# A change to a kernel

A Trainium2 kernel in raw Bass. Each change is traced through the code before it is run; then its result is given, and at the end why.

## The inputs

From the reference program:

~~~python
D_MODEL = 4096
BATCH = 1
SEQ = 256
DEPTH = 2
HEAD_DIM = 128
GRID_W = 64
Q_BLOCK = 128
NORM_EPS = 1e-6
NEG_INF = -1e30
A_HEADS = 16
A_KV_HEADS = 4
ROPE_THETA = 10000.0
B_HEADS = 16
NA_ROWS_MAX = 8
NA_COLS = 16
C_HEADS = 32
C_KV_HEADS = 8
C_WINDOW = 128
A_Q = A_HEADS * HEAD_DIM
A_KV = A_KV_HEADS * HEAD_DIM
B_W = B_HEADS * HEAD_DIM
AB_WIDTH = A_Q + B_W
AB_IN = A_Q + 2 * A_KV + 3 * B_W + AB_WIDTH
C_Q = C_HEADS * HEAD_DIM
C_KV = C_KV_HEADS * HEAD_DIM
C_IN = C_Q + 2 * C_KV + C_Q
N_EVEN = (DEPTH + 1) // 2
N_ODD = DEPTH // 2
kernel_name = "hybrid_gqa_natten_swa_gated_encoder"
_drawn_inputs = setup_inputs
def setup_inputs(seed: int = 0) -> dict:
    key = jax.random.key(seed)
    ks = jax.random.split(key, 12)
    f32 = jnp.float32
    x = jax.random.normal(ks[0], (BATCH, SEQ, D_MODEL), f32)
    norm_w = 1.0 + 0.02 * jax.random.normal(ks[1], (DEPTH, D_MODEL), f32)
    w_in_ab = jax.random.normal(ks[2], (N_EVEN, D_MODEL, AB_IN), f32) * D_MODEL ** -0.5
    w_out_ab = jax.random.normal(ks[3], (N_EVEN, AB_WIDTH, D_MODEL), f32) * AB_WIDTH ** -0.5
    q_norm_a = 1.0 + 0.02 * jax.random.normal(ks[4], (N_EVEN, HEAD_DIM), f32)
    k_norm_a = 1.0 + 0.02 * jax.random.normal(ks[5], (N_EVEN, HEAD_DIM), f32)
    rpb_b = 0.1 * jax.random.normal(ks[6], (N_EVEN, B_HEADS, 2 * NA_ROWS_MAX - 1, 2 * NA_COLS - 1), f32)
    w_in_c = jax.random.normal(ks[7], (N_ODD, D_MODEL, C_IN), f32) * D_MODEL ** -0.5
    w_out_c = jax.random.normal(ks[8], (N_ODD, C_Q, D_MODEL), f32) * C_Q ** -0.5
    sink_c = 0.5 * jax.random.normal(ks[9], (N_ODD, C_HEADS), f32)
    final_norm_w = 1.0 + 0.02 * jax.random.normal(ks[10], (D_MODEL,), f32)
    return {"x": x, "norm_w": norm_w, "w_in_ab": w_in_ab, "w_out_ab": w_out_ab,
            "q_norm_a": q_norm_a, "k_norm_a": k_norm_a, "rpb_b": rpb_b,
            "w_in_c": w_in_c, "w_out_c": w_out_c, "sink_c": sink_c,
            "final_norm_w": final_norm_w}
def setup_inputs(seed=0):
    import zlib
    import numpy as np
    out = dict(_drawn_inputs(seed))
    spreads = {}
    factors = {'norm_w': 8.0,
     'q_norm_a': 8.0,
     'k_norm_a': 8.0,
     'rpb_b': 7.11,
     'sink_c': 5.417,
     'final_norm_w': 2.852}
    for name, (base, spread) in spreads.items():
        noise = np.random.default_rng([zlib.crc32(name.encode()), seed]).standard_normal(out[name].shape)
        drawn = base * np.exp(spread * noise) if base else spread * noise
        out[name] = __import__('jax').numpy.asarray(drawn.astype(out[name].dtype))
    for name, factor in factors.items():
        out[name] = (out[name] * factor).astype(out[name].dtype)
    return out
~~~

## The kernel

This version passes the check below. Parts that the changes do not touch are left out, as marked.

~~~python
from contextlib import ExitStack
import numpy as np
import concourse.bass as bass
from concourse import mybir
ALU = mybir.AluOpType
ACT = mybir.ActivationFunctionType
AX_X = mybir.AxisListType.X
F32 = mybir.dt.float32
F32R = mybir.dt.float32r
P = 128
SEQ = 256
TT = SEQ // P
DM = 4096
KC = DM // P
HD = 128
GRP = 512
HB = GRP // HD
# ... lines 18 to 23 left out
A_HEADS, A_KV_HEADS, B_HEADS, C_HEADS, C_KV_HEADS = 16, 4, 16, 32, 8
# ... lines 25 to 29 left out
B_Q = A_V + A_KV_HEADS * HD
B_K = B_Q + B_HEADS * HD
B_V = B_K + B_HEADS * HD
AB_GATE = B_V + B_HEADS * HD
# ... lines 34 to 37 left out
NB = KC
LATE = 2
EARLY = KC // 2 - LATE
BLOCKS = ([(0, c) for c in range(EARLY)] + [(1, c) for c in range(EARLY)]
          + [(0, EARLY + c) for c in range(LATE)] + [(1, EARLY + c) for c in range(LATE)])
IN_TURN = [(g, c) for g in range(2) for c in range(KC // 2)]
STARTING = ([(g, c) for c in range(4) for g in range(2)] + [(g, c) for g in range(2) for c in range(4, EARLY)]
            + [(g, EARLY + c) for g in range(2) for c in range(LATE)])
RING = 4
# ... lines 47 to 69 stand in the diff
SQUARES_AT = range(14, 30, 2)
TABLES_AT = range(18, 26)
SPINS = 9
QB = 32
NQ = P // QB
# ... lines 75 to 81 stand in the diff
HEAD_STEP = 1
HEAD_GAP = 6
BIAS_AT = range(4, 28, HEAD_GAP)
TO_PROBS, TO_TURN, TO_FETCH, TO_HI, TO_PT, TO_PV, TO_Y, TO_REST = 1, 2, 4, 6, 7, 7, 8, 9
OUT_PIECES = ((0, GRP), (GRP, 2 * GRP), (2 * GRP, 4 * GRP), (4 * GRP, 6 * GRP), (6 * GRP, DM))
END = NB - RING
# ... lines 88 to 91 left out
class Pair:
    def __init__(self, w, cols, out, side, before, batch=None, x_batch=None, v=None, quads=None,
                 heads=0, heads_step=0, combine=(), spare=None):
        self.w, self.cols, self.out, self.side, self.before = w, cols, out, side, before
        self.batch0, self.x_batch0, self.v0 = batch, x_batch, v
        self.turns = BOTH_TURNS if side in ("qk", "h") else ()
        if side in ("k_norm", "k"):
            self.turns += (K_NORM_TURN if side == "k_norm" else K_TURN,)
        if out == "qg":
            self.turns += (A_TURN if w == "in_ab" else C_TURN,)
        self.x_uses = len(self.turns)
        self.second_uses = sum(turn[0] for turn in self.turns)
        self.blocks = IN_TURN if out in ("qg", "vg") else STARTING if before is None else BLOCKS
        self.quads, self.combine, self.spare = {}, combine, spare or out
# ... lines 106 to 111 stand in the diff
            start = next((q for q in self.quads if q <= b < q + QUAD), None)
            self.op.append(op)
            self.ring_op.append(op if start is None else op + 2 * (b - start))
            if start is None:
                self.freed.append(op + 1)
                op += 1
            else:
# ... lines 119 to 128 stand in the diff
                return k, q, b - q
        return None
    def at(self, i):
        self.i = i
        self.n = self.n0 + self.n_step * i
        self.o = self.o0 + self.o_step * i
        self.quad_n = self.quad0 + self.quad_step * i
        self.folds = self.folds0 + self.folds_step * i
        self.pair_w = self.pair_w0 + self.pair_w_step * i
        self.heads = self.heads0 + self.heads_step * i
# ... lines 139 to 146 left out
def plan():
    g = GRP
    out_cols = lambda p0: ((2 * g * p0, 2 * g), (2 * g * p0 + g, 2 * g))
    a = lambda j: ((A_Q + g * j, g), (AB_GATE + g * j, g))
    qk = lambda j: ((B_Q + g * j, g), (B_K + g * j, g))
    vg = lambda j: ((B_V + g * j, g), (AB_GATE + A_HEADS * HD + g * j, g))
    c = lambda j: ((C_Q + g * j, g), (C_GATE + g * j, g))
    kvc = lambda j: ((C_K + g * j, g), (C_V + g * j, g))
    loops = [
        (1, [Pair("in_ab", ((A_K, 0), (A_V, 0)), "kv", "none", None)]),
# ... lines 157 to 185 stand in the diff
        for k, p in enumerate(pairs):
            p.n0, p.n_step, p.x00, p.x_step = n + k, len(pairs), at_x, x_step
            p.last = False
            p.o0, p.o_step = at_op, sum(q.op[NB] for q in pairs)
            p.quad0, p.quad_step = at_quad, sum(len(q.quads) for q in pairs)
            p.folds0, p.folds_step = at_fold, sum(FOLDS for q in pairs if q.quads)
            at_op += p.op[NB]
# ... lines 193 to 198 stand in the diff
            p.second00, p.second_step = at_second, second_step
            at_second += p.second_uses
        n += rounds * len(pairs)
        ops += rounds * pairs[0].o_step
        quads += rounds * pairs[0].quad_step
        folds += rounds * pairs[0].folds_step
        x += rounds * x_step
        second += rounds * second_step
# ... lines 207 to 249 left out
def build(nc, x, x_cols, w_in_ab, w_out_ab, w_in_c, w_out_c, norm_cols, q_norm, k_norm, final_w, bias_b, sinks,
# ... lines 251 to 258 left out
    with ExitStack() as ctx:
# ... lines 260 to 263 left out
        def place(name, shape, dt, at=None):
            size = int(np.prod(shape[1:])) * 4
            where = top[0] if at is None else at
            if at is None:
                top[0] += (size + 31) // 32 * 32
                assert top[0] <= base + arena_bytes - 32, (name, top[0] - base)
            return nc.alloc_sbuf_tensor_at(name, shape, dt, offset=where), where
        h_hi, h_at = place("h_hi", [P, KC, SEQ], F32R)
        h_lo, h_lo_at = place("h_lo", [P, KC, SEQ], F32R)
        y_hi, y_at = place("y_hi", [P, KC, SEQ], F32R)
        y_lo, y_lo_at = place("y_lo", [P, KC, SEQ], F32R)
        raw, _ = place("raw", [P, RING, 2, GRP], F32)
        w_hi, _ = place("w_hi", [P, RING, 2, GRP], F32R)
        w_lo, _ = place("w_lo", [P, RING, 2, GRP], F32R)
        za, _ = place("za", [P, TT, GRP], F32)
        zb, _ = place("zb", [P, TT, GRP], F32)
# ... lines 280 to 285 left out
        pick_hi, _ = place("pick_hi", [P, TT, HD], F32R)
        pick_lo, _ = place("pick_lo", [P, TT, HD], F32R)
# ... lines 288 to 292 left out
        norm_w, _ = place("norm_w", [P, 2, KC], F32)
        sink, _ = place("sink", [P, C_HEADS], F32)
        neg_sink, _ = place("neg_sink", [P, C_HEADS], F32)
        slope, _ = place("slope", [P, C_HEADS], F32)
        sq_cols, _ = place("sq_cols", [P, TT, 8], F32)
        sq_sum, _ = place("sq_sum", [P, TT], F32)
        sq_part, _ = place("sq_part", [P, TT], F32)
        var, _ = place("var", [P, TT * HB], F32)
        minus_half, _ = place("minus_half", [P, TT * HB], F32)
        rms, _ = place("rms", [P, TT], F32)
        head_rms, _ = place("head_rms", [P, TT * HB], F32)
        head_sum, _ = place("head_sum", [P, TT * HB], F32)
        q_scale, _ = place("q_scale", [P, TT * HB], F32)
        neg_max, _ = place("neg_max", [P, TT], F32)
        exp_bias, _ = place("exp_bias", [P, TT], F32)
        sums, _ = place("sums", [P, TT], F32)
        sink_term, _ = place("sink_term", [P, TT], F32)
        total, _ = place("total", [P, TT], F32)
        inv_sum, _ = place("inv_sum", [P, TT], F32)
        warm, _ = place("warm", [P, 1], F32)
        xT, _ = place("xT", [P, KC, SEQ], F32, at=y_at)
        x_in, _ = place("x_in", [P, TT, DM], F32, at=y_at + KC * SEQ * 4)
        spin, _ = place("spin", [P, GRP], F32R, at=p_at)
        x_fin, _ = place("x_fin", [P, TT, DM], F32, at=h_at)
        fin_w, _ = place("fin_w", [P, DM], F32, at=h_at + TT * DM * 4)
        swap, _ = place("swap", [P, TT, GRP], F32, at=q_at)
        head_stage, _ = place("head_stage", [P, NQ, HEAD_X, QB], F32, at=headT_at)
        head_land, _ = place("head_land", [P, NQ, HEAD_X, QB], F32, at=land_at)
        landing, _ = place("landing", [P, NQ, TURN_X, QB], F32, at=headT_at)
        q_stage, _ = place("q_stage", [P, NQ, TURN_X, QB], F32, at=q_at)
        k_stage, _ = place("k_stage", [P, NQ, TURN_X, QB], F32, at=k_at)
        h_stage, _ = place("h_stage", [P, NQ, TURN_X, QB], F32, at=k_lo_at)
        rope_swap, _ = place("rope_swap", [P, TT, GRP], F32, at=y_at + (KC - HB) * SEQ * 4)
        y, _ = place("y", [P, SEQ], F32, at=t_at + 2 * TT * HD * 4)
        norm_bc, _ = place("norm_bc", [P, 2, HD], F32, at=p_at)
        row = lambda at, k: at + k * SEQ * 4
# ... lines 329 to 331 left out
        last = KC - 4
        sums_of = {
# ... lines 334 to 336 left out
            "x2": mixes("sum_x2", (row(h_lo_at, last), row(h_lo_at, last - 4)),
                        (row(h_lo_at, last - 8), row(h_lo_at, last - 12))),
        }
        spares = lambda name, *ats: tuple(
            tuple(place(f"{name}{k}_{part}", [P, 2, GRP], F32R, at=at)[0] for part, at in zip(("hi", "lo"), pair))
            for k, pair in enumerate(ats))
        spare_of = {
            "vg": spares("spare_ab", (v_at, v_lo_at), (row(y_at, last - 4), row(y_lo_at, last - 4))),
            "x1": spares("spare_x1", (v_at, v_lo_at), (row(h_at, last - 8), row(h_lo_at, last - 8))),
            "x1_end": spares("spare_end", (v_at, v_lo_at), (row(h_at, last - 4), row(h_lo_at, last - 4))),
            "qg": spares("spare_c", (row(y_at, last - 12), row(y_lo_at, last - 12)),
# ... lines 348 to 353 stand in the diff
        mix_t, _ = place("mix_t", [P, 2, GRP], F32, at=p_at)
        mix_of = {"vg": (za, zb), "qg": (mix_q, zb), "x1": (mix_q, mix_t), "x2": (mix_q, mix_t)}
        bias, _ = place("bias", [P, TT, SEQ], F32, at=t_at)
        dist, _ = place("dist", [P, TT, SEQ], F32, at=t_at)
        cos_q, sin_q, cos_k, sin_k = (table[:, k] for k in range(4))
        proj = [[ctx.enter_context(nc.psum_tensor(f"proj{g}{t}", [P, GRP], F32)) for t in range(TT)]
                for g in range(2)]
        sc_ps = ctx.enter_context(nc.psum_tensor("sc_ps", [P, TT, SEQ], F32))
# ... lines 362 to 368 stand in the diff
        q_of = lambda tile, i, t: tile[:, t * HB + i]
        def k_of(tile, kv):
            heads = tile[:].rearrange("p (t h) n -> p t h n", t=TT)
            return heads[:, :, kv] if isinstance(kv, int) else \
                heads[:, :, bass.ds(kv, 1)].rearrange("p t a n -> p t (a n)")
        def sem(name):
            return ctx.enter_context(nc.semaphore(name))
        x_loaded = [sem(f"x_loaded{k}") for k in range(DM // GRP)]
# ... lines 377 to 383 left out
        res_loaded = [sem("res_loaded0"), sem("res_loaded1")]
# ... lines 385 to 389 left out
        block_done = sem("block_done")
        last_tile = sem("last_tile")
        drained = [sem("drained0"), sem("drained1")]
# ... lines 393 to 402 left out
        m1_copied = sem("m1_copied")
        folded = sem("folded")
# ... lines 405 to 418 left out
        probs_ready = sem("probs_ready")
# ... lines 420 to 440 left out
        def turn_tiles(p, k):
            if p.side == "h":
                return (za, zb)[k], (k_stage, h_stage)[k], None, None
# ... lines 444 to 452 stand in the diff
                return w_hi[:, slot], w_lo[:, slot]
            return [tile[:] for tile in spare_of[p.spare][r // 2 % 2]]
        def scratch_of(p):
            parts, sums = (za, zb) if p.out in ("vg", "qg") else (parts_v, sums_v)
# ... lines 457 to 460 left out
        def _(sp):
# ... lines 462 to 464 left out
            def load_xT(k):
                first, last_k = XT_PIECES[k]
                sp.dma_start(xT[:, first:last_k], x_cols[:, first:last_k]).then_inc(xT_loaded[k], 16)
# ... lines 468 to 483 left out
            def load_bias(p, i):
                head = (p.batch - 4) * HB + i
                sp.wait_ge(maxima, maxima_after("B", p.batch * HB + i - 1))
# ... lines 487 to 495 left out
            def put_head(p, i):
                sp.wait_ge(head_turned, p.batch * HB + i + 1)
# ... lines 498 to 501 left out
            def body(p):
                w = weights[p.w]
                for b, (g, c) in enumerate(p.blocks):
                    if b >= RING and p.quad_at(b - RING) is not None and p.quad_at(b - RING)[2] < 3:
                        k, _, part = p.quad_at(b - RING)
                        sp.wait_ge(mixed, QUAD * (p.quad_n + k) + part + 1)
# ... lines 508 to 536 left out
                    if p.side == "h" and p.batch0 is None:
                        if b in (8, 10):
                            k = (b - 8) // 2
                            sp.wait_ge(drained[k], 2 * p.n)
                            first = (p.x_batch0 + p.i) * 2 * GRP + k * GRP
# ... lines 542 to 553 left out
                    if p.n0 == X1_FIRST and b in (10, 30):
# ... lines 555 to 559 left out
                        sp.dma_start((za, zb)[k][:], x_rows[:, :, k * GRP:(k + 1) * GRP]).then_inc(res_loaded[k], 16)
# ... lines 561 to 563 left out
                    if p.out == "x2" and b in FIN_AT:
                        k = FIN_AT.index(b)
                        if p.n0 == X2_FIRST and k == 0:
                            sp.wait_ge(block_done, p.o)
# ... lines 568 to 597 left out
        def _(act):
# ... lines 599 to 601 left out
            def split_hi_first():
                for j in range(2):
# ... lines 604 to 607 left out
                    nc.scalar.activation(w_hi[:, 0, j], raw[:, 0, j], ACT.Copy).then_inc((half_w_hi, hi_ready)[j], 1)
                for j in range(2):
                    act.wait_ge(half_loaded[2 + j], 16)
                    nc.scalar.activation(w_hi[:, 1, j], raw[:, 1, j], ACT.Copy).then_inc((half_w_hi, hi_ready)[j], 1)
# ... lines 612 to 619 left out
            def raw_landed(p, m):
                slot = m % RING
                act.wait_ge(raw_loaded[slot], 16 * (p.n * (NB // RING) + m // RING + (slot > 1)))
            def split_hi_at(p, b):
# ... lines 624 to 627 left out
                slot = m % RING
# ... lines 629 to 631 left out
                if not (isinstance(n, int) and n < RING):
                    act.wait_ge(block_done, slot_free_after(p, m))
                raw_landed(p, m)
                nc.scalar.activation(w_hi[:, slot], raw[:, m % RING], ACT.Copy).then_inc(hi_ready, 1)
                act.wait_ge(hi_ready, n + 1)
            def quad_hi(p, k, start, part):
# ... lines 638 to 641 left out
                def hi(r, source, count=1):
                    if r % 2 == 0:
                        act.wait_ge(block_done, slot_free_after(p, start + r // 2))
                    elif r == 5:
                        act.wait_ge(block_done, n + 2)
                    elif earlier is not None:
                        act.wait_ge(block_done, earlier + (6 if r == 1 else 4))
                    elif r == 1:
                        act.wait_ge(block_done, p.o)
                        act.wait_ge(folded, p.folds)
                        act.wait_ge(sums_split, p.combined + (1 if p.combine else 0))
                    dst, _ = weights_of(p, start, r)
                    nc.scalar.activation(dst, source, ACT.Copy).then_inc(hi_ready, count)
# ... lines 655 to 665 left out
                if part == 3:
# ... lines 667 to 669 left out
                    hi(5, mix[:])
                    act.wait_ge(mixed, mixes_done + 4)
                    hi(6, b21, 2)
            def copy_m1(p, b):
# ... lines 674 to 680 stand in the diff
                        hi, _ = sums_of[stage][quad]
                        act.wait_ge(sums_made, 4 * (p.combined + k + 1))
                        _, sums = scratch_of(p)
                        nc.scalar.activation(hi[:], sums, ACT.Copy).then_inc(sums_hi, 1)
# ... lines 685 to 691 stand in the diff
                        nc.scalar.activation(v_hi[:, t], src[:], ACT.Copy, scale=scale).then_inc(v_hi_ready, 1)
                    elif g == 1 and out in ("qg", "vg"):
                        nc.scalar.activation(zb[:, t], src[:], ACT.Silu, scale=scale).then_inc(drained[g], 1)
                    else:
                        nc.scalar.activation((za, zb)[g][:, t], src[:], ACT.Copy, scale=scale).then_inc(drained[g], 1)
            act.wait_ge(minus_half_set, 1)
            nc.scalar.activation(warm[:], minus_half[:, 0:1], ACT.Copy)
            act.wait_ge(norm_loaded, 16)
            split_hi_first()
            def body(p):
                for b in range(NB):
# ... lines 703 to 720 left out
                    if b == 0 and p.before not in (None, "x1", "x2"):
                        drain(p, 1, p.before)
# ... lines 723 to 739 left out
            def attend(p, b):
                i = head_at(p, b, TO_PROBS)
                if i is not None:
# ... lines 743 to 750 left out
                    last.then_inc(probs_ready, 1)
                if head_at(p, b, TO_PROBS) == 0 and p.side in ("A", "C"):
                    act.wait_ge(drained[1], 2 * p.n)
                    if p.batch0 > 0:
                        act.wait_ge(pv_done, p.batch * HB)
                    cols = bass.ds(kv_head(p) * HD, HD)
                    nc.scalar.activation(pick_hi[:], v_hi[:, :, cols].bitcast(F32), ACT.Copy).then_inc(v_picked, 1)
                    nc.scalar.activation(pick_lo[:], v_lo[:, :, cols].bitcast(F32), ACT.Copy).then_inc(v_picked, 1)
# ... lines 759 to 771 left out
                if i is not None:
                    h = p.batch * HB + i
                    row = (p.batch - (8 if p.side == "C" else 0)) * HB + i
# ... lines 775 to 786 left out
        def _(dve):
            def split_lo(p, b):
# ... lines 789 to 792 left out
                slot = m % RING
# ... lines 794 to 800 left out
            def quad_lo(p, k, start, part):
# ... lines 802 to 806 left out
                def lo(r, source, count=1):
                    hi, dst = weights_of(p, start, r)
                    dve.wait_ge(hi_ready, n + r + 1)
                    minus(dst, source, hi.bitcast(F32)).then_inc(lo_ready, count)
                if part == 0:
                    lo(0, b11)
                if part == 1:
                    second = (start + 1) % RING
                    dve.wait_ge(raw_loaded[second], 16 * (p.n * (NB // RING) + (start + 1) // RING + (second > 1)))
# ... lines 816 to 835 left out
            def make_sums(p, b):
                for k, (at, stage, quad, c1) in enumerate(p.combine):
# ... lines 838 to 847 left out
                    a_hi, a_lo = (y_hi, y_lo) if p.w in ("out_ab", "out_c") else (h_hi, h_lo)
                    dve.wait_ge(block_done, p.o)
# ... lines 850 to 859 left out
                    nc.vector.tensor_tensor(s1, a21, a22, ALU.add).then_inc(sums_made, 1)
                    dve.wait_ge(sums_made, done + 2)
                    nc.vector.tensor_tensor(s2, s1, a11, ALU.subtract).then_inc(sums_made, 1)
                    dve.wait_ge(sums_made, done + 3)
                    nc.vector.tensor_tensor(s4, a12, s2, ALU.subtract).then_inc(sums_made, 1)
# ... lines 865 to 887 stand in the diff
                for j in range(2):
                    k = 2 * m + j
                    last = nc.vector.scalar_tensor_tensor(h_lo[:, k], xT[:, k], norm_w[:, 0, k:k + 1],
# ... lines 891 to 913 left out
            def first_squares(b):
# ... lines 915 to 922 left out
                if b == SQUARES_AT[-1] + 1:
                    dve.wait_ge(squared, 8)
                    nc.vector.tensor_reduce(sq_sum[:], sq_cols[:], AX_X, ALU.add).then_inc(squared, 1)
                    dve.wait_ge(squared, 9)
                    nc.vector.tensor_scalar(var[:, 0:TT], sq_sum[:], 1.0 / DM, EPS, ALU.mult, ALU.add).then_inc(var_ready, 1)
# ... lines 928 to 940 left out
            def rope(p, part, for_k):
# ... lines 942 to 944 left out
                heads = za[:].rearrange("p t (h d) -> p (t h) d", d=HD)
                if part == 0:
# ... lines 947 to 951 left out
                    nc.vector.tensor_tensor(rope_swap[:], za[:], za[:], ALU.mult).then_inc(roped, 1)
                if part == 1:
                    dve.wait_ge(roped, s + 1)
                    nc.vector.tensor_reduce(head_sum[:], rope_swap[:].rearrange("p t (h d) -> p (t h) d", d=HD), AX_X,
                                            ALU.add).then_inc(roped, 1)
                    dve.wait_ge(roped, s + 2)
                    nc.vector.tensor_scalar(var[:], head_sum[:], 1.0 / HD, EPS, ALU.mult, ALU.add).then_inc(var_ready, 1)
# ... lines 959 to 973 left out
                if part == 4:
                    dve.wait_ge(roped, s + 7)
                    nc.vector.tensor_tensor(za[:], za[:], rope_swap[:], ALU.add).then_inc(roped, 1)
# ... lines 977 to 983 left out
            def attend(p, b):
                i = head_at(p, b, TO_PROBS)
                if i is not None:
# ... lines 987 to 989 left out
                    if p.side == "B":
                        dve.wait_ge(bias_loaded, 16 * ((p.batch - 4) * HB + i + 1))
# ... lines 992 to 994 left out
                    if p.side == "C":
                        nc.vector.scalar_tensor_tensor(sc_ps[:], dist[:], slope[:, bass.ds(h - 32, 1)], sc_ps[:],
                                                       ALU.mult, ALU.add).then_inc(maxima, 1)
                        dve.wait_ge(maxima, m + 1)
                    dst = exp_bias if p.side == "B" else neg_max
                    nc.vector.tensor_reduce(dst[:], sc_ps[:], AX_X, ALU.max, negate=True).then_inc(maxima, 1)
# ... lines 1001 to 1023 left out
                if i is not None:
                    h = p.batch * HB + i
                    dve.wait_ge(probs_ready, h + 1)
                    if p.side == "C":
                        nc.vector.tensor_tensor(total[:], sums[:], sink_term[:], ALU.add).then_inc(inverses, 1)
                        dve.wait_ge(inverses, inverses_after("C", h) - 1)
                    nc.vector.reciprocal(inv_sum[:], (total if p.side == "C" else sums)[:]).then_inc(inverses, 1)
# ... lines 1031 to 1042 left out
            def finish_y(p, b):
                i = head_at(p, b, TO_REST)
                if i is not None:
                    h = p.batch * HB + i
                    row = (p.batch - (8 if p.side == "C" else 0)) * HB + i
# ... lines 1048 to 1051 left out
            def turn(p, k):
# ... lines 1053 to 1055 left out
                elif p.side == "A":
                    dve.wait_ge(roped, ROPE_STEPS * (p.batch + 3))
# ... lines 1058 to 1080 left out
            def add_x1(p, g, n):
                dve.wait_ge(block_done, p.o + p.op[p.done0] if g == 0 else p.o)
                dve.wait_ge(res_loaded[g], 16 * (n - X1_FIRST + 1))
                for t in range(TT):
                    z = (za, zb)[g]
                    nc.vector.tensor_tensor(z[:, t], proj[g][t][:], z[:, t], ALU.add).then_inc(drained[g], 1)
            def square_x1(p, g):
# ... lines 1088 to 1096 left out
                nc.vector.tensor_tensor(sq_sum[:], sq_sum[:], sq_part[:], ALU.add).then_inc(summed, 1)
            def add_x2(p, g, n, groups):
                s = 4 * (2 * (n - X2_FIRST) + g)
                first = groups * GRP
                cols = bass.ds(first, GRP)
                dve.wait_ge(block_done, p.o + p.op[p.done0] if g == 0 else p.o)
                if not isinstance(s, int) or s:
                    dve.wait_ge(x2_steps, s)
                for t in range(TT):
                    nc.vector.tensor_tensor(za[:, t], proj[g][t][:], x_fin[:, t, cols], ALU.add).then_inc(drained[g], 1)
# ... lines 1107 to 1112 left out
                nc.vector.tensor_tensor(sq_sum[:], sq_sum[:], sq_part[:], ALU.add).then_inc(x2_steps, 1)
                for t in range(TT):
                    nc.vector.tensor_tensor(x_fin[:, t, cols], za[:, t], fin_w[:, cols], ALU.mult).then_inc(x2_steps, 1)
            def body(p):
                for b in range(NB):
# ... lines 1118 to 1123 left out
                    if p.side in ("A", "B", "C"):
                        finish_y(p, b)
                        if p.side == "C" and p.batch0 == 8 and b == 0:
                            dve.wait_ge(dist_loaded, 16)
                        attend(p, b)
                    if p.n0 == 0 and b + AHEAD < NB and p.blocks[b + AHEAD][0] == 0:
# ... lines 1130 to 1137 stand in the diff
                        drain_v(p, 1, p.n - 1)
                    if b == p.done0 and p.out == "vg":
                        drain_v(p, 0, p.n)
                    if b == 0 and p.before == "x1":
                        add_x1(p, 1, p.n - 1)
                    if b == 0 and p.before == "x2":
                        add_x2(p, 1, p.n - 1, (p.n - 1 - X2_FIRST) * 2 + 1)
                    if b == p.done0 and p.out == "x1":
# ... lines 1146 to 1161 left out
            for t in range(TT):
                one = slice(t, t + 1)
                for g in range(2):
# ... lines 1165 to 1169 left out
                    nc.vector.tensor_tensor_reduce(swap[:, g], za[:, g], za[:, g], 1.0, 0.0, ALU.mult, ALU.add,
                                                   sq_part[:, one]).then_inc(end_squared, 1)
# ... lines 1172 to 1180 left out
                nc.vector.tensor_tensor(x_fin[:, t, cols], za[:, 1], fin_w[:, cols], ALU.mult).then_inc(x2_steps, 1)
# ... lines 1182 to 1188 left out
        def _(pe):
            def three_passes(dst, hi, lo, r_hi, r_lo, start, stop, more=False):
                nc.tensor.matmul(dst, hi, r_hi, start=start, stop=False, skip_group_check=more)
                nc.tensor.matmul(dst, hi, r_lo, start=False, stop=False, skip_group_check=more)
                return nc.tensor.matmul(dst, lo, r_hi, start=False, stop=stop, skip_group_check=more)
# ... lines 1194 to 1196 left out
            def first_blocks(g):
                for j in range(2):
# ... lines 1199 to 1206 left out
                    for dst, toks in tiles:
                        nc.tensor.matmul(dst, h_lo[:, j, toks], w_hi[:, g, j], start=False, stop=False)
                    pe.wait_ge((half_w_lo, lo_ready)[j], g + 1)
                    for dst, toks in tiles:
                        last = nc.tensor.matmul(dst, h_hi[:, j, toks], w_lo[:, g, j], start=False, stop=False)
                last.then_inc(block_done, 1)
            def product(p, b):
                g, c = p.blocks[b]
# ... lines 1215 to 1224 stand in the diff
                    pe.wait_ge(x_split, H_FIRST_X + c // 2 + 1)
                if p.n0 in (X1_FIRST, X2_FIRST) and g == 0:
                    first = 0 if p.n0 == X1_FIRST else 32
                    pe.wait_ge(y_split, first + 2 * c + 2)
                for j, t in [(j, t) for j in range(2) for t in range(TT)]:
                    if (j, t) == (1, 0) and p.side in ("A", "B", "C"):
                        values(p, b)
# ... lines 1232 to 1239 stand in the diff
                c1, c2 = p.quads[start]
                hi, lo = (y_hi, y_lo) if p.w in ("out_ab", "out_c") else (h_hi, h_lo)
                s_hi, s_lo = sums_of[p.out][k]
                (x11, x21), (x12, x22) = proj
                opens, closes = k == 0, start == p.last_quad
                of_tile = lambda c, t: [[tile[:, 2 * c + j, t * P:(t + 1) * P] for tile in (hi, lo)] for j in range(2)]
                of_sum = lambda r: [[tile[:, r, j] for tile in (s_hi, s_lo)] for j in range(2)]
                def times(r, left, dst, first, final, count=1):
# ... lines 1248 to 1271 stand in the diff
                    toks = slice(t * P, (t + 1) * P)
                    for b in range(END, NB):
                        g, c = p.blocks[b]
                        if t == 0:
                            pe.wait_ge(lo_ready, p.o + p.op[b] + 1)
                        for j in range(2):
                            k = 2 * c + j
                            last = three_passes(proj[g][t][:], y_hi[:, k, toks], y_lo[:, k, toks], w_hi[:, b % RING, j],
                                                w_lo[:, b % RING, j], False, k == KC - 1, True)
                        if c == KC // 2 - 1:
                            last.then_inc(last_tile, 1)
            def attend(p, b):
                kv = kv_head(p)
                i = head_at(p, b, 0)
                if i is not None:
# ... lines 1287 to 1292 stand in the diff
                    for t in range(TT):
                        last = three_passes(sc_ps[:, t].rearrange("p (t n) -> p t n", t=TT), q_of(qT_hi, i, t),
                                            q_of(qT_lo, i, t), k_hi, k_lo, True, True)
                    last.then_inc(scored, 1)
            def values(p, b):
                i = head_at(p, b, TO_PV)
                if i is not None:
                    h = p.batch * HB + i
# ... lines 1301 to 1305 left out
                    else:
                        cols, hi, lo = slice(0, HD), pick_hi, pick_lo
                        if i == 0:
                            pe.wait_ge(v_picked, 2 * (p.batch + 1 - (0 if p.side == "A" else 4)))
# ... lines 1310 to 1361 left out
def kernel(**inputs):
# ... lines 1363 to 1382 left out
    for name, val in arrays.items():
        ins[f"in_{name}"] = np.ascontiguousarray(val)
        aps.append(nc.dram_tensor(f"in_{name}", val.shape, mybir.dt.from_np(val.dtype), kind="ExternalInput").ap())
# ... lines 1386 to 1389 left out
~~~

## The check

Each version is built for the chip and then run in the instruction-level simulator with its race detector on. The run must end, and the outputs must be finite and agree with the reference within bounds. A version can fail by a data race, a semaphore race, a deadlock, NaN or inf, wrong values, a read of memory that it has not written, or a refusal by the build. The simulator fills memory that was never written with NaN and refuses most reads of bytes that still belong to an earlier tile. The race detector takes semaphore waits and drains, with what follows from them, as order. Queue order serves between TensorE's matmuls and transposes, except in the row-tile case below; on another engine it does not order a compute instruction's write after an earlier compute instruction's read, whatever the distance. It also counts as data races, when nothing orders them, two engines on one PSUM bank and 32-partition quadrant, reads included; two matmuls from different row tiles of one tiling mode into one bank and quadrant; and two Pool instructions in which different Q7 cores both read or both write the same 16 partitions, the cores being counted from each operand's start partition. A wait on an engine's compute instruction covers its earlier compute instructions. Most reads of SBUF or PSUM bytes last written under another tensor's name are refused, padding included.

## Change 1, to the kernel above

~~~diff
--- before.py
+++ after.py
@@ -47,23 +47,24 @@
 AHEAD = 2
 QUAD = 4
 OPS = 8
-FOLDS = 7
+FOLDS = 8
 def with_quads(first, second, end=()):
     blocks, quads = [], {}
-    for e in first:
-        if isinstance(e, tuple):
-            c1, c2 = e
-            quads[len(blocks)] = e
-            blocks += [(0, c1), (1, c1), (1, c2), (0, c2)]
-        else:
-            blocks.append((0, e))
-    return blocks + [(1, c) for c in second] + list(end), quads
+    for g, part in enumerate((first, second)):
+        for e in part:
+            if isinstance(e, tuple):
+                c1, c2 = e
+                quads[len(blocks)] = e
+                blocks += [(0, c1), (1, c1), (1, c2), (0, c2)]
+            else:
+                blocks.append((g, e))
+    return blocks + list(end), quads
 REST1, REST2 = [0, 1, *range(4, KC // 2)], [0, 1, *range(6, KC // 2)]
-VG_QUADS = with_quads([*REST1[:12], (2, 3), *REST1[12:]], REST1)
-X1_QUADS = with_quads([*REST1[:12], (2, 3), *REST1[12:]], REST1)
-TWO_QUADS = with_quads([*REST2[:5], (2, 3), *REST2[5:9], (4, 5), *REST2[9:]], REST2)
-LAST_QUADS = with_quads([*REST2[:3], (2, 3), *REST2[3:7], (4, 5), *REST2[7:-2]], REST2[:-2],
-                        [(g, EARLY + c) for g in range(2) for c in range(LATE)])
+ONE_QUAD = with_quads([*REST1[:12], (2, 3), *REST1[12:]], REST1)
+TWO_QUADS = with_quads([*REST2[:6], (2, 3), *REST2[6:], (4, 5)], REST2)
+LATE_QUADS = with_quads([*REST2, (2, 3)], [*REST2[:6], (4, 5), *REST2[6:]])
+LAST_QUAD = with_quads([*REST1[:5], (2, 3)], REST1[:-2],
+                       [(0, c) for c in REST1[5:-2]] + [(g, EARLY + c) for g in range(2) for c in range(LATE)])
 XT_PIECES = ((0, 1), (1, 2)) + tuple((k, k + 2) for k in range(2, KC, 2))
 ORDERED = 10
 X_AT = range(11, 27, 2)
@@ -75,7 +76,7 @@
 HEAD_X = 3 * TT
 TURN_X = TT * HB
 BOTH_TURNS = ((0, 0, 2, 5), (1, 3, 6, 9))
-K_NORM_TURN, K_TURN = (0, 5, 7, 10), (0, 0, 2, 9)
+K_NORM_TURN, K_TURN = (0, 5, 7, 10), (0, 0, 2, 12)
 A_TURN, C_TURN = (1, 25, 28, 31), (1, 24, 28, 31)
 K_ROPE_AT, Q_ROPE_AT = (0, 1, 2, 3, 4), (17, 18, 19, 23, 24)
 SP_LEAD = 5
@@ -106,6 +107,8 @@
         if quads is not None:
             self.blocks, self.quads = quads
         self.done0 = self.blocks.index((0, KC // 2 - 1)) + 1
+        if quads is not None:
+            self.done0 = max(self.done0, max(self.quads) + QUAD)
         self.heads0, self.heads_step = heads, heads_step
         self.op, self.ring_op, self.freed, op = [], [], [], 0
         for b in range(NB):
@@ -119,10 +122,12 @@
                 self.freed.append(op + OPS)
                 op += OPS if b == start + QUAD - 1 else 0
         self.op.append(op)
-        self.second_at = None
+        self.late_first = None
         if self.quads:
             self.last_quad = max(self.quads)
-            self.second_at = next(b for b in range(self.last_quad + QUAD, NB) if self.blocks[b][0] == 1)
+            late = [b for b in range(self.last_quad + QUAD, NB) if self.blocks[b][0] == 0]
+            self.late_first = late[0] if late and self.blocks[late[0] - 1][0] == 1 else None
+            self.fold0_at = self.done0 if self.late_first is None else self.last_quad + QUAD + 1
     def quad_at(self, b):
         for k, q in enumerate(self.quads):
             if q <= b < q + QUAD:
@@ -157,29 +162,32 @@
         (1, [Pair("in_ab", a(0), "qg", "k_norm", "kv", v=0)]),
         (3, [Pair("in_ab", a(1), "qg", "A", "qg", batch=0)]),
         (1, [Pair("in_ab", qk(0), "qk", "A", "qg", batch=3)]),
-        (1, [Pair("in_ab", vg(0), "vg", "qk", "qk", v=1, quads=VG_QUADS, heads=16, combine=((5, "vg", 0, 2),))]),
+        (1, [Pair("in_ab", vg(0), "vg", "qk", "qk", v=1, quads=ONE_QUAD, heads=16, combine=((5, "vg", 0, 2),))]),
         (2, [Pair("in_ab", qk(1), "qk", "B", "vg", batch=4),
-             Pair("in_ab", vg(1), "vg", "qk", "qk", v=2, quads=VG_QUADS, heads=20, heads_step=4)]),
+             Pair("in_ab", vg(1), "vg", "qk", "qk", v=2, quads=ONE_QUAD, heads=20, heads_step=4)]),
         (1, [Pair("in_ab", qk(3), "qk", "B", "vg", batch=6)]),
         (1, [Pair("in_ab", vg(3), "vg", "qk", "qk", v=4)]),
         (1, [Pair("out_ab", out_cols(0), "x1", "B", "vg", batch=7)]),
-        (1, [Pair("out_ab", out_cols(1), "x1", "h", "x1", x_batch=0, quads=X1_QUADS, heads=32,
+        (1, [Pair("out_ab", out_cols(1), "x1", "h", "x1", x_batch=0, quads=ONE_QUAD, heads=32,
                   combine=((6, "x1", 0, 2), (26, "x1", 1, 4)))]),
-        (1, [Pair("out_ab", out_cols(2), "x1", "h", "x1", x_batch=1, quads=TWO_QUADS, heads=32)]),
-        (1, [Pair("out_ab", out_cols(3), "x1", "h", "x1", x_batch=2, quads=X1_QUADS, heads=32, spare="x1_end")]),
+        (1, [Pair("out_ab", out_cols(2), "x1", "h", "x1", x_batch=1, quads=LATE_QUADS, heads=32)]),
+        (1, [Pair("out_ab", out_cols(3), "x1", "h", "x1", x_batch=2, quads=ONE_QUAD, heads=32, spare="x1_end")]),
         (1, [Pair("in_c", kvc(0), "kv", "h", "x1", x_batch=3, combine=((15, "qg", 0, 2), (19, "qg", 1, 4)))]),
         (1, [Pair("in_c", c(0), "qg", "k", "kv", v=5, quads=TWO_QUADS, heads=32)]),
-        (3, [Pair("in_c", c(1), "qg", "C", "qg", batch=8)]),
+        (1, [Pair("in_c", c(1), "qg", "C", "qg", batch=8)]),
+        (2, [Pair("in_c", c(2), "qg", "C", "qg", batch=9)]),
         (1, [Pair("in_c", kvc(1), "kv", "C", "qg", batch=11)]),
         (1, [Pair("in_c", c(4), "qg", "k", "kv", v=6, quads=TWO_QUADS, heads=48)]),
-        (3, [Pair("in_c", c(5), "qg", "C", "qg", batch=12)]),
+        (1, [Pair("in_c", c(5), "qg", "C", "qg", batch=12)]),
+        (2, [Pair("in_c", c(6), "qg", "C", "qg", batch=13)]),
         (1, [Pair("out_c", out_cols(0), "x2", "C", "qg", batch=15)]),
-        (1, [Pair("out_c", out_cols(1), "x2", "none", "x2", quads=X1_QUADS, heads=64,
+        (1, [Pair("out_c", out_cols(1), "x2", "none", "x2", quads=ONE_QUAD, heads=64,
                   combine=((6, "x2", 0, 2), (26, "x2", 1, 4)))]),
         (1, [Pair("out_c", out_cols(2), "x2", "none", "x2", quads=TWO_QUADS, heads=64)]),
-        (1, [Pair("out_c", out_cols(3), "x2", "none", "x2", quads=LAST_QUADS, heads=64)]),
+        (1, [Pair("out_c", out_cols(3), "x2", "none", "x2", quads=LAST_QUAD, heads=64)]),
     ]
     n = x = second = ops = quads = folds = combined = 0
+    quads_before = False
     for rounds, pairs in loops:
         x_step, second_step = sum(p.x_uses for p in pairs), sum(p.second_uses for p in pairs)
         at_x, at_second, at_op, at_quad, at_fold = x, second, ops, quads, folds
@@ -193,6 +201,8 @@
             at_quad += len(p.quads)
             p.pair_w0, p.pair_w_step = at_fold // FOLDS, sum(1 for q in pairs if q.quads)
             at_fold += FOLDS if p.quads else 0
+            p.after_quads = quads_before
+            quads_before = bool(p.quads)
             p.combined = combined
             combined += len(p.combine)
             at_x += p.x_uses
@@ -348,6 +358,7 @@
                          (row(y_at, last - 8), row(y_lo_at, last - 8))),
             "x2": spares("spare_x2", (k_at, k_lo_at), (v_at, v_lo_at)),
         }
+        folds_c = [place(f"folds_c{k}", [P, TT, GRP], F32, at=row(y_at, last - 12 + 4 * k))[0] for k in range(2)]
         parts_v, _ = place("parts_v", [P, TT, GRP], F32, at=v_at)
         sums_v, _ = place("sums_v", [P, TT, GRP], F32, at=v_lo_at)
         mix_q, _ = place("mix_q", [P, 2, GRP], F32, at=q_lo_at)
@@ -362,7 +373,7 @@
         o_bank = ctx.enter_context(nc.psum_tensor("o_bank", [P, GRP], F32))
         o_ps = o_bank[:, :SEQ]
         m1, m6 = (ctx.enter_context(nc.psum_tensor(name, [P, GRP], F32)) for name in ("m1", "m6"))
-        m7 = o_bank
+        m7, m5 = o_bank, sc_ps[:].rearrange("p t n -> p (t n)")
         flat = lambda tile: tile[:].rearrange("p a x r -> p (a x r)")
         by_tokens = lambda ap: ap.rearrange("p q t r -> p t q r")
         gateT = by_tokens(head_land[:, :, 2 * TT:])
@@ -444,9 +455,9 @@
             if p.side == "qk":
                 return (za, zb)[k], (q_stage, k_stage)[k], (qT_hi, kT_hi)[k], (qT_lo, kT_lo)[k]
             return za, (k_stage, q_stage)[k], (kT_hi, qT_hi)[k], (kT_lo, qT_lo)[k]
-        def folds_of(p):
-            one, two = (zb, za) if p.out in ("vg", "qg") else (parts_v, sums_v)
-            return one[:, 0], one[:, 1], two[:, 0]
+        def folds_of(out):
+            one, two = {"vg": (zb, za), "qg": folds_c}.get(out, (parts_v, sums_v))
+            return one[:, 0], one[:, 1], two[:, 0], two[:, 1]
         def weights_of(p, start, r):
             if r % 2 == 0:
                 slot = (start + r // 2) % RING
@@ -674,7 +685,7 @@
                 if p.quads and b == p.last_quad + QUAD:
                     act.wait_ge(folded, p.folds)
                     act.wait_ge(block_done, p.o + p.op[p.last_quad] + OPS)
-                    nc.scalar.activation(folds_of(p)[0], m1[:], ACT.Copy).then_inc(m1_copied, 1)
+                    nc.scalar.activation(folds_of(p.out)[0], m1[:], ACT.Copy).then_inc(m1_copied, 1)
             def sums_hi_at(p, b):
                 for k, (at, stage, quad, _) in enumerate(p.combine):
                     if b == at + 1:
@@ -685,7 +696,9 @@
             def drain(p, g, out):
                 act.wait_ge(block_done, p.o + p.op[p.done0] if g == 0 else p.o)
                 if g == 0 and p.quads:
-                    act.wait_ge(folded, p.folds + FOLDS)
+                    act.wait_ge(folded, p.folds + 6)
+                if g == 1 and p.after_quads:
+                    act.wait_ge(folded, p.folds)
                 for t in range(TT):
                     src, scale = proj[g][t], rms[:, t:t + 1]
                     if (g, out) in ((0, "vg"), (1, "kv")):
@@ -865,23 +878,35 @@
             def fold(p, b):
                 add = lambda dst, a, b: nc.vector.tensor_tensor(dst, a, b, ALU.add).then_inc(folded, 1)
                 (x11, x21), (x12, x22) = [[bank[:] for bank in group] for group in proj]
-                f1, f2, f3 = folds_of(p)
+                if b == 0 and p.after_quads:
+                    _, f2, _, f4 = folds_of(p.before)
+                    dve.wait_ge(folded, p.folds - 2)
+                    dve.wait_ge(block_done, p.o)
+                    add(x12, x12, f2)
+                    add(x22, x22, f4)
+                    dve.wait_ge(folded, p.folds)
+                if not p.quads:
+                    return
+                f1, f2, f3, f4 = folds_of(p.out)
                 if b == p.last_quad + QUAD:
                     dve.wait_ge(m1_copied, p.pair_w + 1)
                     dve.wait_ge(block_done, p.o + p.op[p.last_quad] + OPS)
                     add(f2, m6[:], f1)
                     dve.wait_ge(folded, p.folds + 1)
                     add(f3, m7[:], f2)
-                if b == p.last_quad + QUAD + 1:
                     dve.wait_ge(folded, p.folds + 2)
-                    add(f2, x22, f2)
-                    dve.wait_ge(folded, p.folds + 3)
-                    add(x22, x22, f3)
-                    add(x12, x12, f2)
-                if b == p.second_at:
-                    dve.wait_ge(block_done, p.o + p.op[p.second_at])
+                    add(f2, m5, f2)
+                    add(f4, m5, f3)
+                if b == p.fold0_at:
+                    dve.wait_ge(folded, p.folds + 4)
+                    dve.wait_ge(block_done, p.o + p.op[p.fold0_at if p.late_first is None else p.last_quad + QUAD])
                     add(x11, x11, f1)
                     add(x21, x21, f3)
+                if b == p.late_first:
+                    dve.wait_ge(folded, p.folds + 6)
+                    dve.wait_ge(block_done, p.o + p.op[p.late_first])
+                    add(x12, x12, f2)
+                    add(x22, x22, f4)
                     dve.wait_ge(folded, p.folds + FOLDS)
             def first_x(m):
                 dve.wait_ge(first_hi, m + 1)
@@ -1130,8 +1155,7 @@
                         first_x(p.blocks[b + AHEAD][1])
                     make_sums(p, b)
                     split_lo(p, b)
-                    if p.quads:
-                        fold(p, b)
+                    fold(p, b)
                     if p.n0 == 0:
                         first_squares(b)
                     if b == 0 and p.before == "kv":
@@ -1215,10 +1239,10 @@
                 hi, lo = (y_hi, y_lo) if p.w in ("out_ab", "out_c") else (h_hi, h_lo)
                 slot = b % RING
                 pe.wait_ge(lo_ready, p.o + p.op[b] + 1)
-                if p.quads and b == p.second_at:
-                    pe.wait_ge(folded, p.folds + 5)
-                elif c == 0 and p.n0 > 0:
+                if c == 0 and p.n0 > 0:
                     pe.wait_ge(drained[g], 2 * p.n)
+                if p.quads and b == p.late_first:
+                    pe.wait_ge(folded, p.folds + 6)
                 if p.n0 == 0 and g == 0:
                     pe.wait_ge(first_split, c + 1)
                 if p.n0 == X1_FIRST + 4 and g == 0:
@@ -1232,8 +1256,8 @@
                     k = 2 * c + j
                     toks = slice(t * P, (t + 1) * P)
                     last = three_passes(proj[g][t][:], hi[:, k, toks], lo[:, k, toks], w_hi[:, slot, j],
-                                        w_lo[:, slot, j], k == 0 and not (p.quads and g == 1),
-                                        k == KC - 1 or b + 1 == p.second_at and j == 1, bool(p.quads) and g == 1)
+                                        w_lo[:, slot, j], k == 0 and not (p.quads and (g, t) == (1, 0)),
+                                        k == KC - 1, bool(p.quads))
                 last.then_inc(block_done, 1)
             def quad(p, k, start, part):
                 n = p.o + p.op[start]
@@ -1248,24 +1272,25 @@
                     right_hi, right_lo = weights_of(p, start, r)
                     pe.wait_ge(lo_ready, n + r + 1)
                     for j, (a_hi, a_lo) in enumerate(left):
-                        last = three_passes(dst[:], a_hi, a_lo, right_hi[:, j], right_lo[:, j],
-                                            first and j == 0, final and j == 1)
+                        last = three_passes(dst, a_hi, a_lo, right_hi[:, j], right_lo[:, j],
+                                            first and j == 0, final and j == 1, True)
                     last.then_inc(block_done, count)
                 if part == 0:
                     if opens:
                         pe.wait_ge(drained[1], 2 * p.n)
                         pe.wait_ge(y_made, p.heads)
+                        pe.wait_ge(probs_ready, p.heads)
                         pe.wait_ge(sums_split, p.combined + (1 if p.combine else 0))
-                    times(0, of_tile(c1, 0), m1, opens, closes)
-                    times(1, of_sum(3), x12, opens, closes)
+                    times(0, of_tile(c1, 0), m1[:], opens, closes)
+                    times(1, of_sum(3), x12[:], opens, False)
                 if part == 1:
-                    times(2, of_sum(0), x22, opens, closes)
-                    times(3, of_sum(2), m7, opens, closes)
+                    times(2, of_sum(0), m5, opens, closes)
+                    times(3, of_sum(2), m7[:], opens, closes)
                 if part == 2:
-                    times(4, of_tile(c2, 0), x11, False, False)
-                    times(5, of_sum(1), m6, opens, closes)
+                    times(4, of_tile(c2, 0), x11[:], False, False)
+                    times(5, of_sum(1), m6[:], opens, closes)
                 if part == 3:
-                    times(6, of_tile(c2, 1), x21, False, False, 2)
+                    times(6, of_tile(c2, 1), x21[:], False, False, 2)
             def last_blocks(p):
                 pe.wait_ge(folded, p.folds + FOLDS)
                 for t in range(TT):
@@ -1287,6 +1312,8 @@
                     h = p.batch * HB + i
                     if i == 0:
                         pe.wait_ge(x_split, p.x0)
+                        if p.after_quads:
+                            pe.wait_ge(folded, p.folds - 2)
                     if p.batch0 > 0 or i > 0:
                         pe.wait_ge(probs_ready, h)
                     k_hi, k_lo = (k_of(tile, i if p.side == "B" else kv) for tile in (kT_hi, kT_lo))
~~~

### Trace

1. Hunks in order.
- FOLDS goes 7→8. `with_quads` places quads in either part. ONE_QUAD is the old order under a new name; TWO_QUADS, LATE_QUADS and LAST_QUAD are new orders.
- K_TURN's last entry goes 9→12.
- `done0` is at least `max(quads) + QUAD`. `second_at` becomes `late_first` and `fold0_at`.
- Pairs are re-planned, c loops split 1+2, and `after_quads` is added.
- `folds_c` is placed over y_hi rows 16..23. m5 is the sc_ps bank. `folds_of(out)` returns four tiles.
- ACT `drain` waits folds+6 for g=0, and p.folds for g=1 after quads.
- DVE `fold` is rewritten, partly deferred to the next pair's b=0, and called for every pair.
- PE: `product`, `quad` and `attend` waits, start/stop flags and destinations.

2. Orders. REST1 is 0,1,4..15.
- ONE_QUAD: twelve blocks, quad at 12..15, then (0,14),(0,15) at 16,17, then 14 seconds. `done0`=18, `fold0_at`=18, `late_first`=None, since no g=0 block follows a g=1 block there: the block before b=16 is (0,c2).
- TWO_QUADS: quads at 6 and 16, `done0`=20.
- LATE_QUADS: quads at 12 and 22, `done0`=26.
- LAST_QUAD: quad at 5..8, seconds 9..20, then (0,·) from 21. `late_first`=21, `fold0_at`=10. The last four blocks are (0,14),(0,15),(1,14),(1,15), which match END=28.
Each covers 32 blocks.

3. Is the algebra kept? Old: f2=m6+f1, f3=m7+f2, then m5 (held in x22) added to each. New: `add(f2, m5, f2)`, `add(f4, m5, f3)`, x12+=f2, x22+=f4, x11+=f1, x21+=f3. These are the same sums. The wait on folds+2 stands before the overwrite of f2, so f3's read of it is done.

4. PSUM start flags. x12 is opened by `times(1, of_sum(3), x12[:], opens, False)`, and product skips start for (g,t)=(1,0). x22 is opened by product at k==0. x11 and x21 are opened by block (0,0), before any quad. LATE_QUADS opens x12 at block 12, before its seconds. Nothing is opened twice.

5. m5 in the scores bank. PE waits `probs_ready` ≥ p.heads (16, 20, 24, 32, 48, 64) before the quad. Afterwards `attend` waits folded ≥ p.folds−2, which is six of the earlier pair's eight, past both m5 reads. That closes the bank for sides A, B and C.

6. Counts across pairs. The next pair's p.folds is the former's start+8. At b=0 `dve.wait_ge(folded, p.folds - 2)` asks for start+6, then two adds bring p.folds, then a wait for p.folds. With `late_first` set no pair follows. In the two-round vg loop, qk(1) follows quads both times; c(1) is split from c(2) for the same reason. The counts agree.

7. Does the x11/x21 fold end with a wait? The code is:
`if b == p.fold0_at:` wait folds+4, wait block_done, `add(x11, x11, f1)`, `add(x21, x21, f3)`. The closing `dve.wait_ge(folded, p.folds + FOLDS)` now stands inside `if b == p.late_first`. Formerly it followed these same two adds. With `late_first` None, VectorE waits nothing after them.

8. Who reads x11 next? For out_cols(1), x1, `fold0_at`=`done0`=18. In that very b, after `fold(p, b)`, the body reaches `add_x1`. Its waits are `block_done` ≥ p.o+p.op[18] and `res_loaded[0]`. PE block counts up to 18 do not depend on folded 5 or 6: the only PE product wait on folds+6 is under `p.late_first`. The residual DMA does not follow the fold either. Then `tensor_tensor(z[:, t], proj[g][t][:], z[:, t], ALU.add)` reads proj[0][0]=x11 and proj[0][1]=x21, just written on the same engine.

9. Could queue order serve? The Trainium skill's VectorE page says the per-op DRAIN does not make a same-engine read-after-write safe without a semaphore. It also reports that one intervening op removed the stale read on silicon, and one op does stand between each write and read here. The check, though, takes semaphore waits and drains as order, and grants queue order to TensorE alone. Neither `add_x1` wait covers folded 6, so the read is unordered. `add_x2` has the same gap at b=20 in TWO_QUADS: its `x2_steps` wait does not follow from the fold.

10. ACT's own g=0 drain does wait `p.folds + 6`, so qg and vg through ACT are closed. Whether `copy_m1` precedes `drain` in ACT's body at b=20 for TWO_QUADS is left out.

11. Do f2 and f4 survive until the next pair's b=0? For x1, f2=parts_v[:,1] and f4=sums_v[:,1], written at b=16. The out_cols(1) pair combines at 6 and 26. `scratch_of(p)` for x1 is `parts_v, sums_v`. Step b=26 writes s1, s2, s4 there, and ACT reads the whole `sums` into a [4 sums, 2, 128] operand: 1024 floats, the full 4 KiB of sums_v. So f4 is overwritten between b=16 and the next b=0, and x22 would get sums rather than m5+f3. In the old order both tiles were consumed by b=18. The x2 pair repeats it with (26,"x2",1,4). That is a second fault, giving wrong values on every schedule that runs to the end.

12. Other fold tiles. folds_c overlays spare_c at rows 16..23; f1 is written after the quad's block_done, and all four slices are written under the new name before they are read. Batch 12 writes row 16 only after DVE has passed b=0. For vg, zb's next writer is the ACT drain of g=1, which waits p.folds. Both hold.

13. `K_TURN` 12 only moves a turn step by three blocks; its consumers wait on counters, and the full body is left out.

14. Weighing. The run would meet the unordered read of x11 at b=18 of out_cols(1) before the clobber at b=26, and the values are compared only at the end. The race rests on the detector refusing a same-engine read-after-write with one op between. If it accepts that, wrong values from step 11 remain. A pass would need both to be harmless. The forecast is a data race on proj[0], with wrong values as the second candidate.

Verdict before the run: it fails with a data race (chance of passing: 5 in 100).

### Result

The version failed with a data race.

~~~text
RaceCondition: Single-core race (core 0)
READ(proj00) without proper synchronization with prior op WRITE(proj00) which is DVE instruction #1064, but this READ is only synchronized with DVE instructions through #1063.
Prior Instruction I-10619 : DVE TensorTensor wait:S[block_done]>=482 out=[dt.float32@proj00_set:[[512, 128], [1, 512]]] in=[dt.float32@proj00_set:[[512, 128], [1, 512]], dt.float32@parts_v_141_set:[[1024, 128], [1, 512]]] op=AluOpType.add  update:S[folded]++1
Current Instruction I-10623 : DVE TensorTensor wait:S[res_loaded0]>=32 out=[dt.float32@za_56_set:[[1024, 128], [1, 512]]] in=[dt.float32@proj00_set:[[512, 128], [1, 512]], dt.float32@za_56_set:[[1024, 128], [1, 512]]] op=AluOpType.add  update:S[drained0]++1
~~~

## Trying a fix

Step 8: WRITE #1064 (I-10619) is the fold into `x11`, READ I-10623 is `add_x1`; DVE is synchronized only through #1063. A wait at `fold0_at` also covers `add_x2`. Step 11's clobber needs `(26, ..., 1, 4)` moved past the next pair's b=0; for x2 that needs `LATE_QUADS`.

~~~diff
--- before.py
+++ after.py
@@ -170,6 +170,7 @@
         (1, [Pair("out_ab", out_cols(0), "x1", "B", "vg", batch=7)]),
         (1, [Pair("out_ab", out_cols(1), "x1", "h", "x1", x_batch=0, quads=ONE_QUAD, heads=32,
-                  combine=((6, "x1", 0, 2), (26, "x1", 1, 4)))]),
-        (1, [Pair("out_ab", out_cols(2), "x1", "h", "x1", x_batch=1, quads=LATE_QUADS, heads=32)]),
+                  combine=((6, "x1", 0, 2),))]),
+        (1, [Pair("out_ab", out_cols(2), "x1", "h", "x1", x_batch=1, quads=LATE_QUADS, heads=32,
+                  combine=((6, "x1", 1, 4),))]),
         (1, [Pair("out_ab", out_cols(3), "x1", "h", "x1", x_batch=2, quads=ONE_QUAD, heads=32, spare="x1_end")]),
         (1, [Pair("in_c", kvc(0), "kv", "h", "x1", x_batch=3, combine=((15, "qg", 0, 2), (19, "qg", 1, 4)))]),
@@ -183,6 +184,7 @@
         (1, [Pair("out_c", out_cols(0), "x2", "C", "qg", batch=15)]),
         (1, [Pair("out_c", out_cols(1), "x2", "none", "x2", quads=ONE_QUAD, heads=64,
-                  combine=((6, "x2", 0, 2), (26, "x2", 1, 4)))]),
-        (1, [Pair("out_c", out_cols(2), "x2", "none", "x2", quads=TWO_QUADS, heads=64)]),
+                  combine=((6, "x2", 0, 2),))]),
+        (1, [Pair("out_c", out_cols(2), "x2", "none", "x2", quads=LATE_QUADS, heads=64,
+                  combine=((6, "x2", 1, 4),))]),
         (1, [Pair("out_c", out_cols(3), "x2", "none", "x2", quads=LAST_QUAD, heads=64)]),
     ]
@@ -903,4 +905,5 @@
                     add(x11, x11, f1)
                     add(x21, x21, f3)
+                    dve.wait_ge(folded, p.folds + 6)
                 if b == p.late_first:
                     dve.wait_ge(folded, p.folds + 6)
~~~

The wait for `p.folds + 6` orders both `proj[0]` writes before either residual reader. `parts_v` and `sums_v` then keep f2 and f4 until b=0 of the next pair, and the sums made at 6 precede the quad at 12, guarded by `sums_split`. Combine totals stay the same. The risks are left-out waits in `make_sums`, something tied to the block order of the x2 pair, and another fault that the first race hid. Chance of passing: 66 in 100.

The patched version passed the check.

The run confirms that the patched version passes the check; it was not run on a chip. For the check, the wait cures the race. The `combine` edits were not run alone, so they are not proven. "needs" is too strong both times: sums finished before the fold at 16 would also miss f2 and f4, and `LATE_QUADS` goes with the choice of b=6, the block at which the first quad of `TWO_QUADS` opens and waits for the sums; it is not shown to be the only order that works. The patch gives up `TWO_QUADS` in one x2 pair.

## Why change 1 failed

The deciding rule comes from the check's text: on VectorE a semaphore wait or drain orders a read after a write, and queue order serves TensorE only. In the passing kernel `dve.wait_ge(folded, p.folds + FOLDS)` stood directly after these adds and protected them.

The VectorE page reports stale same-engine reads without a semaphore, but also that one intervening op removed them. One op stands between each write and its read here, so a chip likely reads correctly.

On a chip. Only the checker objects to this; by the code and the pages no harm to the result on a chip follows (not run).

The trace in hindsight. The forecast was right. Steps 7 and 8 decided it, and they hold. The result settles step 9's doubt: one op in between does not satisfy the detector. Step 11's second fault is in the code: sums made at b=26 overwrite f4 in `sums_v`, which must last until the next pair's b=0; whether f2 in `parts_v` goes too rests on left-out lines. No run showed it alone. The patched version does not have it, since the second sums of x1 and x2 are now made at b=6 of the next pair, after its fold at b=0. Step 12's claim on when batch 12 writes row 16, and step 13, rest on left-out lines, as step 13 says of itself.

To carry over. When a fold is split and its closing wait moves into one branch, check every remaining path for a later read of what the fold wrote, on the same engine too unless it is TensorE, and recheck what writes the fold tiles whose life grew.
